# A change to a kernel

A Trainium2 kernel in raw Bass. Each change is traced through the code before it is run; then its result is given, and at the end why.

## The inputs

From the reference program:

~~~python
D_MODEL = 1024
BATCH = 1
SEQ = 512
DEPTH = 2
DEC_BATCH = 8
DEC_SEQ = 1
PAST_LEN = 4096
PAGE_SIZE = 128
CHUNK = 128
A_GROUPS = 4
D_A = D_MODEL // 2
A_GROUP_DIM = D_A // A_GROUPS
D_B = D_MODEL // 2
CONV_B_WIDTH = 3
D_C = D_MODEL // 2
CONV_C_WIDTH = 31
N_BRANCHES = 3
D_BR = D_MODEL // 2
D_IN = 2 * D_A + 3 * D_B + 2 * D_C + N_BRANCHES * D_MODEL
N_KEYS = 128
N_EXPERTS = N_KEYS * N_KEYS
PEER_HEADS = 8
PEER_TOPK = 16
D_KEY = 256
D_KEY_HALF = D_KEY // 2
PEER_BLOCK = 128
EPS = 1e-6
kernel_name = "gated_branch_chunkmlp_shortconv_conformer_peer_decode"
_drawn_inputs = setup_inputs
def setup_inputs(seed: int = 0) -> dict:
    key = jax.random.key(seed)
    ks = jax.random.split(key, 30)
    f32 = jnp.float32
    nrm = lambda k, shape, s: jax.random.normal(k, shape, f32) * s
    return {
        "x_prompt": nrm(ks[0], (BATCH, SEQ, D_MODEL), 1.0),
        "x_sample": nrm(ks[1], (DEC_BATCH, DEC_SEQ, D_MODEL), 1.0),
        "c_prompt": nrm(ks[2], (BATCH, D_MODEL), 1.0),
        "c_sample": nrm(ks[3], (DEC_BATCH, D_MODEL), 1.0),
        "state_conv_b": nrm(ks[4], (DEPTH, DEC_BATCH, CONV_B_WIDTH - 1, D_B), 0.5),
        "state_conv_c": nrm(ks[5], (DEPTH, DEC_BATCH, CONV_C_WIDTH - 1, D_C), 0.5),
        "norm_g": 1.0 + nrm(ks[6], (DEPTH, 2, D_MODEL), 0.1),
        "final_g": 1.0 + nrm(ks[7], (D_MODEL,), 0.1),
        "ada_w": nrm(ks[8], (DEPTH, D_MODEL, 6 * D_MODEL), 0.5 * D_MODEL ** -0.5),
        "ada_b": nrm(ks[9], (DEPTH, 6 * D_MODEL), 0.05),
        "w_in": nrm(ks[10], (DEPTH, D_MODEL, D_IN), D_MODEL ** -0.5),
        "ln_a_g": 1.0 + nrm(ks[11], (DEPTH, D_A), 0.1),
        "ln_a_b": nrm(ks[12], (DEPTH, D_A), 0.1),
        "w_spatial": nrm(ks[13], (DEPTH, A_GROUPS, CHUNK, CHUNK), CHUNK ** -0.5),
        "b_spatial": 1.0 + nrm(ks[14], (DEPTH, A_GROUPS, CHUNK), 0.1),
        "conv_b_w": nrm(ks[15], (DEPTH, CONV_B_WIDTH, D_B), CONV_B_WIDTH ** -0.5),
        "conv_c_w": nrm(ks[16], (DEPTH, CONV_C_WIDTH, D_C), CONV_C_WIDTH ** -0.5),
        "conv_c_b": nrm(ks[17], (DEPTH, D_C), 0.1),
        "ln_c_g": 1.0 + nrm(ks[18], (DEPTH, D_C), 0.1),
        "ln_c_b": nrm(ks[19], (DEPTH, D_C), 0.1),
        "w_branch": nrm(ks[20], (DEPTH, N_BRANCHES, D_BR, D_MODEL), D_BR ** -0.5),
        "w_out": nrm(ks[21], (DEPTH, D_MODEL, D_MODEL), D_MODEL ** -0.5),
        "peer_w_query": nrm(ks[22], (DEPTH, D_MODEL, PEER_HEADS * D_KEY), D_MODEL ** -0.5),
        "peer_sub_keys": nrm(ks[23], (DEPTH, PEER_HEADS, 2, N_KEYS, D_KEY_HALF), D_KEY_HALF ** -0.5),
        "peer_u": nrm(ks[24], (DEPTH, N_EXPERTS, D_MODEL), D_MODEL ** -0.5),
        "peer_v": nrm(ks[25], (DEPTH, N_EXPERTS, D_MODEL), PEER_HEADS ** -0.5),
    }
def setup_inputs(seed=0):
    import zlib
    import numpy as np
    out = dict(_drawn_inputs(seed))
    spreads = {}
    factors = {'b_spatial': 2.833, 'ln_c_g': 2.865, 'ln_c_b': 3.403}
    for name, (base, spread) in spreads.items():
        noise = np.random.default_rng([zlib.crc32(name.encode()), seed]).standard_normal(out[name].shape)
        drawn = base * np.exp(spread * noise) if base else spread * noise
        out[name] = __import__('jax').numpy.asarray(drawn.astype(out[name].dtype))
    for name, factor in factors.items():
        out[name] = (out[name] * factor).astype(out[name].dtype)
    return out
~~~

## The kernel

This version passes the check below. Parts that the changes do not touch are left out, as marked.

~~~python
from contextlib import ExitStack
import concourse.bass as bass
from concourse import mybir
F32 = mybir.dt.float32
F32R = mybir.dt.float32r
U32 = mybir.dt.uint32
ALU = mybir.AluOpType
ACT = mybir.ActivationFunctionType
AX_X = mybir.AxisListType.X
P = 128
D = 1024
KC = D // P
SEQ = 512
NS = 8
T = SEQ + NS
HT = T // 2
H1P = SEQ - HT
NC = 1 + NS
# ... lines 19 to 22 left out
NMOD = 6 * KC
# ... lines 24 to 27 left out
GT = T - ND
RT_TOK, RT_N = 98, 4
# ... lines 30 to 38 left out
T_V, T_U, T_B, T_C, T_BB, T_BR, T_O, T_Q, T_EU, T_ED = 0, 4, 8, 16, 24, 28, 64, 72, 88, 216
NT = T_ED + NBLK
RAW_PER_SLOT = NT // 4
MIX, FIRST_UP = 5, HP // 4
MIXED = MIX * FIRST_UP
def mixed_tile(p):
    i, s = divmod(p, MIX)
# ... lines 46 to 51 stand in the diff
TILE_STEP = {4 * FIRST_BATCHES + n: (0, w) for n, w in enumerate(OWN_STEPS)}
for _l in range(1, DEPTH):
    TILE_STEP |= {4 * BATCHES * _l + n: (_l - 1, w) for n, w in enumerate(NEXT_STEPS)}
    TILE_STEP |= {4 * BATCHES * _l + len(NEXT_STEPS) + n: (_l, w) for n, w in enumerate((GAP_1,) * 4 + OWN_STEPS[4:])}
assert len(OWN_STEPS) + len(NEXT_STEPS) == NMOD and sorted(TILE_STEP) == list(range(4 * FIRST_BATCHES, NMOD * DEPTH))
# ... lines 57 to 59 left out
def before(g):
    n = RAW_TILES.index(g)
    return RAW_TILES[n - 2] if n >= 2 else None
def loads_at(l, w):
    return [g for g in RAW_TILES if TILE_STEP[g][0] == l and TILE_STEP.get(before(g)) == (l, w - 1)]
def loads_first(l):
    return [g for g in RAW_TILES if TILE_STEP[g][0] == l and (before(g) is None or TILE_STEP[before(g)][0] < l)]
# ... lines 67 to 101 left out
    def link(self, ins):
        self.do(ins)
        self.settle()
# ... lines 105 to 110 left out
def build(nc, stream, x_t, c_t, final_g, ada_params, params, hist_b, hist_c, sub_keys,
# ... lines 112 to 115 left out
    rows_v = stream.rearrange("l n p k m -> (l n p) (k m)")
    hid_elems = hid_tok.rearrange("p j t -> (p j t)").unsqueeze(1)
    stream = stream.rearrange("l n p k m -> (l n) p k m")
    with ExitStack() as ctx:
        def sb(stack, name, shape, dt=F32):
            return stack.enter_context(nc.sbuf_tensor(name, shape, dt))
        def sem(name):
            return ctx.enter_context(nc.semaphore(name))
# ... lines 124 to 126 left out
        a_hi = sb(ctx, "a_hi", [P, KC * T], F32R)
        a_lo = sb(ctx, "a_lo", [P, KC * T], F32R)
        x = sb(ctx, "x", [P, KC, T])
        par = sb(ctx, "par", [P, NPAR])
        ada_par = sb(ctx, "ada_par", [P, DEPTH, NMOD + 2 * KC])
        ada_row = sb(ctx, "ada_row", [NC, 512])
        cond_silu = sb(ctx, "cond_silu", [P, KC, NC])
        mod = sb(ctx, "mod", [P, NMOD, NC])
        mod_scale = sb(ctx, "mod_scale", [P, 2, KC, NC])
# ... lines 136 to 154 left out
        rstd = sb(trunk, "rstd", [P, T])
        merged = sb(trunk, "merged", [P, KC, T])
# ... lines 157 to 244 left out
        pg = ctx.enter_context(nc.psum_tensor("pg", [P, 2, 2, 512], F32))
        pm = ctx.enter_context(nc.psum_tensor("pm", [P, 4, 512], F32))
        raw_in = [sem(f"raw_in{s}") for s in range(4)]
        cond_in, x_in, fin_in, ada_par_in = sem("cond_in"), sem("x_in"), sem("fin_in"), sem("ada_par_in")
        first_in = [sem(f"first_in{b}") for b in range(FIRST_BATCHES)]
# ... lines 250 to 256 left out
        ada_used, ada_row_ready, ada_prod, mod_taken = (sem(n) for n in ("ada_used", "ada_row_ready", "ada_prod", "mod_taken"))
        sq_ready, sq_used = sem("sq_ready"), sem("sq_used")
        std_ready, nb_ready, hi_of_nb, a_part = (sem(n) for n in ("std_ready", "nb_ready", "hi_of_nb", "a_part"))
# ... lines 260 to 292 left out
        counts_from_one = [mod_taken, lo_ready, *pg_free, s_prod, s_copied, *hid_out, *g_out, g_free, rt_ready, rt_prod]
        counts_from_two = [g_prod]
        own_act, own_dve, own_pool = sem("own_act"), sem("own_dve"), sem("own_pool")
# ... lines 296 to 298 left out
        def act_chunk(t, k, h):
            return t[:, k * T + h * HT:k * T + (h + 1) * HT]
        def ring(hi, slot):
            return (w_hi if hi else w_lo)[:, slot]
        def gated_parts(g):
            if g % 2:
                return tuple(t[:, 0:4 * ND].rearrange("p (j t) -> p j t", j=4) for t in (a_hi, a_lo))
# ... lines 306 to 308 left out
        def bank(d):
            return pg[:, d // 2, d % 2] if d < 4 else pm[:, d - 4]
# ... lines 311 to 314 left out
        def samples(t):
            return t[:, :].rearrange("p (k t) -> p k t", k=KC)[:, :, SEQ:T]
        first_tiles = [raw[:, :, :, :], *(t[:, 0:4 * KC * P].rearrange("p (s k m) -> p s k m", s=4, k=KC) for t in (
            merged[:, :, :].rearrange("p k t -> p (k t)"), ys[:, :, :, :].rearrange("p b c t -> p (b c t)"))), last_first[:, :, :, :]]
        gap_tiles = [t[:, 0:KC * P].rearrange("p (k m) -> p k m", k=KC) for z in range(2) for t in (
            hid_in01[:, z].rearrange("p j t -> p (j t)"), gate_in01[:, z].rearrange("p b x -> p (b x)"))]
# ... lines 321 to 326 stand in the diff
        @block.sync
        def _(sp):
            for count in counts_from_one:
                sp.sem_inc(count, 1)
            for count in counts_from_two:
# ... lines 332 to 343 stand in the diff
            for l in range(DEPTH):
                if l == 0:
                    sp.dma_start(fin_g[:, :], final_g).then_inc(fin_in, 16)
                    sp.wait_ge(ada_used, 4)
                for s in range(4):
                    if l:
                        sp.wait_ge(lo_ready, l * NT + (s - 3) + 1)
                    load(l, NMOD + s, s)
                with sp.Fori(1, T_Q // 4) as i:
                    for s in range(4):
                        sp.wait_ge(lo_ready, l * NT + i * 4 + (s - 3) + 1)
                        load(l, i * 4 + (NMOD + s), s)
                for n in range(T_Q, T_EU + 8):
                    sp.wait_ge(lo_ready, l * NT + (n - 3) + 1)
                    load(l, NMOD + (mixed_tile(n - T_Q) if n < T_Q + MIXED else n), n % 4)
                with sp.Fori(0, NBLK // 4) as i:
                    for s in range(4):
                        sp.wait_ge(lo_ready, l * NT + i * 4 + (T_EU + 8 + s - 3) + 1)
                        load(l, i * 4 + (NMOD + T_EU + 8 + s), s)
                        sp.wait_ge(hid_ready, l * NBLK + i * 4 + (s + 1))
                        sp.dma_start(hidden_dram[:, bass.ds(i * 4 + s, 1), :].rearrange("p o t -> p (o t)"), hid[:, s, 0:ND]).then_inc(hid_out[s], 16)
                        sp.dma_start(hid_tok[:, bass.ds(i * 4 + s, 1), :].rearrange("p o t -> p (o t)"), hid[:, s, ND:T]).then_inc(hid_out[s], 16)
                with sp.Fori((T_ED + 8) // 4, NT // 4) as i:
                    for s in range(4):
                        sp.wait_ge(lo_ready, l * NT + i * 4 + (s - 3) + 1)
                        load(l, i * 4 + (NMOD + s), s)
            for k in range(KC):
                sp.wait_ge(y_fin, k + 1)
                sp.dma_start(y_out[:, k, :], x[:, k, :]).then_inc(y_done, 16)
            sp.wait_ge(y_done, KC * 16)
        @block.gpsimd
        def _(pool):
# ... lines 376 to 387 left out
            own.settle()
            pool.sem_inc(consts, 1)
            own.restart()
            for l in range(DEPTH):
# ... lines 392 to 397 stand in the diff
                    pool.dma_start(glu_s[:, c, :, 0:WC - 1], hist_c[bass.ds(l, 1)].rearrange(
                        "o p c s w -> p (o c) s w")[:, c]).then_inc(par_in, 16)
                    pool.dma_start(cin_s[:, c, :, 0:WB - 1], hist_b[bass.ds(l, 1)].rearrange(
                        "o p c s w -> p (o c) s w")[:, c]).then_inc(par_in, 16)
                if l == 0:
                    pool.wait_ge(ada_used, 4 * FIRST_BATCHES)
# ... lines 404 to 416 left out
                pool.dma_start(v_out[bass.ds(l, 1)].rearrange("o s d -> (o s) d"), v_tok[P - NS:P, 4, :]).then_inc(early_out, 16)
# ... lines 418 to 429 left out
                own.link(pool.tensor_scalar(ys[:, 2, c, 0:SEQ], glu[:, c, 0:SEQ], w_c[:, c, 0:1],
                                            p_("conv_c_b")[:, c:c + 1], ALU.mult, ALU.add))
                for k in range(1, WC):
                    own.link(pool.tensor_scalar(pool_tmp[:, :], glu[:, c, k:k + SEQ], w_c[:, c, k:k + 1], None, ALU.mult))
                    own.link(pool.tensor_tensor(ys[:, 2, c, 0:SEQ], ys[:, 2, c, 0:SEQ], pool_tmp[:, :], ALU.add))
# ... lines 435 to 448 left out
                def one_lo(n):
                    pool.wait_ge(one_hi_ready, l * NSUB + (n + 1))
                    g = g_lo[:, n * GS:(n + 1) * GS].unsqueeze(2).to_broadcast([P, GS, P])
                    own.link(pool.tensor_tensor(one_j[:, n % 2, 1], one_j[:, n % 2, 1].bitcast(F32), g, ALU.mult))
# ... lines 453 to 472 left out
        def _(act):
            own = Steps(act, own_act)
            def split(l, q, k):
                s = k % 4
                act.wait_ge(raw_in[s], (l * RAW_PER_SLOT + q + (1 + k // 4)) * 16)
                act.copy(ring(True, s), raw[:, s]).then_inc(hi_ready, 1)
            def read_product(l, m, g, dst, func, **kw):
                act.wait_ge(prod, l * NM + m)
                for h in range(2):
                    own.do(act.activation(dst(h), pg[:, g % 2, h, 0:HT], func, **kw))
                own.settle()
                act.sem_inc(pg_free[g % 2], 1)
            def square(l, base, n):
                k = n if base else UPDATE_ORDER[n]
                if n >= 2:
                    act.wait_ge(sq_used, l * (2 * KC) + (base * KC + n - 1))
                if l and base == 0:
                    act.wait_ge(x_upd, (l - 1) * KC + n + 1)
                    if n == 0:
                        act.wait_ge(x_smp, l)
                act.activation(sq[:, n % 2, :], x[:, k, :], ACT.Square).then_inc(sq_ready, 1)
            def std(l, base, scale):
                act.wait_ge(sq_used, l * (2 * KC) + (base + 1) * KC)
                for h in range(2):
                    act.activation(rstd[:, h * HT:(h + 1) * HT], pm[:, h, 0:HT], ACT.Sqrt, bias=eps_t[:, 0:1], scale=scale).then_inc(std_ready, 1)
            def prepare_roots():
                act.activation(root_of_one[:, 0:1], ones[:, 0:1], ACT.Sqrt)
            def ada_rows(b):
                act.wait_ge(ada_used, 4 * (b + 1))
                own.link(act.copy(ada_row[:, :], ada_bank(b)[0:NC, :]))
                act.sem_inc(ada_row_ready, 1)
            def load_ada(g):
                layer, n = divmod(g, NMOD)
                act.sem_inc(passed, 1)
                z = RAW_TILES.index(g) % 2
                act.dma_start(ada_raw[:, z], stream[layer * (NMOD + NT) + n]).then_inc(ada_in[z], 16)
            def load_gap(l, n):
                act.sem_inc(passed, 1)
                act.dma_start(gap_tiles[n], stream[l * (NMOD + NT) + 4 * FIRST_BATCHES + n]).then_inc(gap_in, 16)
            def ada_before(l, w):
                for g in loads_at(l, w):
                    act.wait_ge(ada_used, before(g) + 1)
                    load_ada(g)
            def ada_after(l, w):
                for b in batches_at(l, w):
                    ada_rows(b)
            def modulate(l, w):
                shift = 3 * KC * w
                nth = (l * 2 + w) * (KC + 1)
                def prompt(k, n):
# ... lines 523 to 531 stand in the diff
            act.wait_ge(consts, 1)
            own.link(act.activation(cond_silu[:, :, :], cond[:, :, :], ACT.Silu))
            act.sem_inc(silu_ready, 1)
# ... lines 535 to 560 stand in the diff
                    for g in loads_first(l):
                        load_ada(g)
                own.restart()
                act.wait_ge(trunk_init, l + 1)
                for t in range(5):
                    if t < 4:
                        act.wait_ge(v_prod, l * 4 + (t + 1))
                    else:
# ... lines 569 to 581 stand in the diff
                act.sem_inc(u_ready, 1)
                for c in range(BC):
                    n = T_B + 2 * c
                    ada_before(l, n)
# ... lines 586 to 589 left out
                    split(l, 1, 8 + 2 * c)
                    ada_after(l, n)
                    ada_before(l, n + 1)
                    act.wait_ge(prod, l * NM + (n + 2))
                    split(l, 1, 8 + 2 * c + 1)
                    ada_after(l, n + 1)
                for c in range(BC):
                    n = T_C + 2 * c
                    ada_before(l, n)
                    ada_before(l, n + 1)
# ... lines 600 to 602 left out
                    split(l, 1, 16 + 2 * c)
                    if c == 0:
                        act.wait_ge(vt_prod, l + 1)
                        for g in range(BC):
                            own.do(act.copy(vs_t[:, g, :], pm[:, 0, g * P + P - NS:g * P + P]))
# ... lines 608 to 610 left out
                    split(l, 1, 16 + 2 * c + 1)
                for c in range(BC):
                    ada_before(l, T_BB + c)
                    act.wait_ge(prod, l * NM + (T_BB + c + 1))
                    split(l, 7, c)
                    ada_after(l, T_BB + c)
                own.restart()
                def merged_hi(ks):
                    for k in ks:
                        act.wait_ge(merged_ready, l * KC + (k + 1))
                        act.copy(a_hi[:, k * T:(k + 1) * T], merged[:, k, :]).then_inc(mhi_ready, 1)
                act.wait_ge(early_out, (l + 1) * (16 * (2 + BC)))
                act.wait_ge(src_ready, l * 3 + 2)
                for b in range(3):
                    for step in range(12):
                        n = T_BR + 12 * b + step
                        ada_before(l, n)
# ... lines 628 to 641 left out
                        split(l, 0, n + 4)
                        ada_after(l, n)
                        if step == 2:
                            act.wait_ge(src_ready, l * 3 + (b + 1))
                            own.link(act.copy(y_hi[:, :, :], ys[:, b, :, :]))
# ... lines 647 to 654 left out
                        if b == 1 and step == 10:
                            act.wait_ge(c_sqsum, (l + 1) * BC)
                            for h in range(2):
                                own.do(act.activation(rstd[:, h * HT:(h + 1) * HT], pm[:, 2 + h, 0:HT], ACT.Sqrt,
# ... lines 659 to 706 left out
                def split_m(m):
                    act.wait_ge(raw_in[m % 4], (l * RAW_PER_SLOT + (1 + m // 4)) * 16)
                    act.copy(ring(True, m % 4), raw[:, m % 4]).then_inc(hi_ready, 1)
# ... lines 710 to 738 left out
                for block in range(FIRST_UP, NBLK):
# ... lines 740 to 748 left out
                    if block < G_FROM:
# ... lines 750 to 755 left out
                        if k == PIECES - 1 and t:
                            act.wait_ge(rt_prod, l * RT_N + t + 1)
                            own.link(act.copy(rt[:, :, (t - 1) * RT_TOK:t * RT_TOK],
                                              pm[:, 0, 0:3 * RT_TOK].rearrange("p (c t) -> p c t", c=3)))
                            act.sem_inc(rt_ready, 1)
                        if block == G_FROM - 1:
                            own.link(act.copy(g_hi[:, :], rt[:, 2, :]))
# ... lines 763 to 795 left out
            for n in range(KC):
                square(DEPTH, 0, n)
            std(DEPTH, 0, 1.0 / D)
        @block.vector
        def _(dve):
            own = Steps(dve, own_dve)
            tt = dve.tensor_tensor
            def split(l, m, s):
                dve.wait_ge(hi_ready, l * NT + m + 1)
                tt(ring(False, s), raw[:, s], ring(True, s).bitcast(F32), ALU.subtract).then_inc(lo_ready, 1)
# ... lines 806 to 810 left out
            def spread(t, n, size):
                return t.unsqueeze(2).to_broadcast([t.shape[0], t.shape[1], n])
            def root(nth):
                for h in range(2):
                    dve.wait_ge(std_ready, nth * 2 + h + 1)
# ... lines 816 to 847 stand in the diff
                dve.sem_inc(mod_taken, 1)
            def ada_taken(l, w):
                for b in batches_at(l, w - 2):
                    take_ada(b)
            def scale_of(l, w):
                at = KC + 3 * KC * w
                own.link(dve.tensor_scalar(mod_scale[:, w], mod[:, at:at + KC, :], 1.0, None, ALU.add))
                own.link(tt(mod_scale[:, w], mod_scale[:, w], spread(ada_par[:, l, NMOD + w * KC:NMOD + (w + 1) * KC], NC, KC), ALU.mult))
            dve.wait_ge(consts, 1)
# ... lines 857 to 871 stand in the diff
                for t in range(5):
                    dve.wait_ge(v_gelu, l * 5 + (t + 1))
                    own.link(dve.bn_stats(v_stat[:, t, :], v_tok[:, t, :]))
                    own.link(dve.bn_aggr(v_mv[:, t, :], v_stat[:, t, :]))
                dve.sem_inc(v_stats, 1)
                dve.wait_ge(par_in, (l + 1) * (16 * (1 + 2 * BC)))
                for s in range(4):
                    split(l, 4 + s, s)
                dve.wait_ge(v_std, l + 1)
                own.link(dve.reciprocal(v_rstd[:, :], v_rstd[:, :]))
                for c in range(BC):
                    ada_taken(l, T_U + c)
                    for t in ((0, 1), (2, 3), (4,), ())[c]:
                        own.do(dve.tensor_scalar(v_tok[:, t, :], v_tok[:, t, :], v_mv[:, t, 0:1], v_rstd[:, t:t + 1],
                                                 ALU.subtract, ALU.mult))
                    own.settle()
                    if c >= 2:
                        wide = p_(("ln_a_g", "ln_a_b")[c - 2]).unsqueeze(1).to_broadcast([P, 5, 512])
                        own.link(tt(v_tok[:, :, :], v_tok[:, :, :], wide, (ALU.mult, ALU.add)[c - 2]))
                    split(l, T_B + c, c)
                dve.sem_inc(v_ready, 1)
                def times_factor(l, n, c, wide, narrow, w, count):
# ... lines 894 to 896 left out
                    own.do(tt(wide[:, c, w - 1:w - 1 + HT], pg[:, g, 0, 0:HT], fac[:, c % 2, 0:HT], ALU.mult))
                    own.do(tt(wide[:, c, w - 1 + HT:w - 1 + SEQ], pg[:, g, 1, 0:H1P], fac[:, c % 2, HT:SEQ], ALU.mult))
                    own.do(tt(narrow[:, c, :, w - 1], pg[:, g, 1, H1P:HT], fac[:, c % 2, SEQ:T], ALU.mult))
# ... lines 900 to 902 left out
                for c in range(BC):
                    n = T_B + 2 * c
                    split(l, n + 4, 0 if c % 2 == 0 else 2)
# ... lines 906 to 908 left out
                    split(l, n + 5, 1 if c % 2 == 0 else 3)
                dve.sem_inc(cin_ready, 1)
                w_b = p_("conv_b").rearrange("p (c w) -> p c w", c=BC)
                def conv_b(c):
                    own.link(dve.tensor_scalar(ys[:, 0, c, 0:SEQ], cin[:, c, 0:SEQ], w_b[:, c, 0:1], None, ALU.mult))
                    for k in range(1, WB):
                        own.link(dve.scalar_tensor_tensor(out=ys[:, 0, c, 0:SEQ], in0=cin[:, c, k:k + SEQ], scalar=w_b[:, c, k:k + 1],
                                                          in1=ys[:, 0, c, 0:SEQ], op0=ALU.mult, op1=ALU.add))
                def conv_b_samples():
                    for c in range(BC):
                        own.do(tt(prod_s[:, c], cin_s[:, c], w_b[:, c, :].unsqueeze(1).to_broadcast([P, NS, WB]), ALU.mult))
                    own.settle()
                    for c in range(BC):
                        own.do(dve.tensor_reduce(ys[:, 0, c, SEQ:T], prod_s[:, c], AX_X, ALU.add))
                    own.settle()
                def mix(l, g, first):
                    dve.wait_ge(mix_prod, l * BC + (first + 1))
                    own.link(tt(mix_t[:, :].rearrange("p (c t) -> p c t", c=4), pm[:, g, :].rearrange("p (c t) -> p c t", c=4),
                                p_("b_s")[:, g * P:(g + 1) * P].unsqueeze(1).to_broadcast([P, 4, P]), ALU.add))
                    own.do(tt(ys[:, 1, g, 0:SEQ], mix_t[:, :], ys[:, 1, g, 0:SEQ], ALU.mult))
                    own.do(dve.tensor_scalar(tmp8[:, :], vs_t[:, g, :], p_("w_s00")[:, g:g + 1], p_("b_s")[:, g * P:g * P + 1],
                                             ALU.mult, ALU.add))
                    own.settle()
                    own.link(tt(ys[:, 1, g, SEQ:T], ys[:, 1, g, SEQ:T], tmp8[:, :], ALU.mult))
                dve.wait_ge(u_ready, l + 1)
                for c in range(BC):
                    n = T_C + 2 * c
                    split(l, n + 4, 0 if c % 2 == 0 else 2)
                    conv_b(c)
                    times_factor(l, n + 1, c, glu, glu_s, WC, 4 + c)
                    split(l, n + 5, 1 if c % 2 == 0 else 3)
# ... lines 940 to 949 left out
                def conv_c(n):
                    for c, k in [taps.pop(0) for _ in range(min(n, len(taps)))]:
                        if k == 0:
                            own.link(dve.tensor_scalar(ys[:, 2, c, 0:SEQ], glu[:, c, 0:SEQ], w_c[:, c, 0:1],
                                                       p_("conv_c_b")[:, c:c + 1], ALU.mult, ALU.add))
# ... lines 955 to 961 left out
                for c in range(BC):
                    take(l, T_BB + c + 1)
                    ada_taken(l, T_BB + c)
                    for h in range(2):
                        s_ = slice(h * HT, (h + 1) * HT)
                        own.do(tt(ys[:, 0, c, s_], pg[:, c % 2, h, 0:HT], ys[:, 0, c, s_], ALU.mult))
                    release(c)
                    split(l, T_BB + 4 + c, c)
# ... lines 970 to 972 left out
                def centre_c():
                    dve.wait_ge(c_sum, l + 1)
                    for h in range(2):
                        own.do(dve.tensor_scalar(mean[:, h * HT:(h + 1) * HT], pm[:, h, 0:HT], 1.0 / 512, None, ALU.mult))
                    own.settle()
                    for c in range(BC):
                        own.do(tt(ys[:, 2, c, :], ys[:, 2, c, :], mean[:, :], ALU.subtract))
                    own.settle()
                    dve.sem_inc(c_cent, 1)
                def normalise_c():
                    dve.wait_ge(c_std, l + 1)
                    own.link(dve.reciprocal(rstd[:, :], rstd[:, :]))
                    for c in range(BC):
                        own.do(tt(ys[:, 2, c, :], ys[:, 2, c, :], rstd[:, :], ALU.mult))
                    own.settle()
                    dve.sem_inc(c_norm, 1)
                def merged_lo(ks):
                    for k in ks:
                        dve.wait_ge(mhi_ready, l * KC + (k + 1))
                        tt(a_lo[:, k * T:(k + 1) * T], merged[:, k, :], a_hi[:, k * T:(k + 1) * T].bitcast(F32), ALU.subtract
                           ).then_inc(mlo_ready, 1)
                dve.wait_ge(early_out, (l + 1) * (16 * (2 + BC)))
                for b in range(3):
                    for step in range(12):
                        n = T_BR + 12 * b + step
                        if not (step < 4 or 6 <= step < 10):
# ... lines 999 to 1001 left out
                            for d in (2 * q, 2 * q + 1):
# ... lines 1003 to 1005 left out
                                for h in range(2):
                                    s_ = slice(h * HT, (h + 1) * HT)
                                    own.do(tt(merged[:, d, s_] if b == 0 else sig[:, d % 4, s_], pg[:, m % 2, h, 0:HT],
                                              sig[:, d % 4, s_], ALU.mult))
# ... lines 1010 to 1012 left out
                            for d in (2 * q, 2 * q + 1) if b else ():
                                own.link(tt(merged[:, d, :], merged[:, d, :], sig[:, d % 4, :], ALU.add))
# ... lines 1015 to 1017 left out
                        split(l, n + 4, step % 4)
                        ada_taken(l, n)
                        if step == 2:
                            dve.wait_ge(yhi_ready, l * 3 + (b + 1))
                            own.link(tt(y_lo[:, :, :], ys[:, b, :, :], y_hi[:, :, :].bitcast(F32), ALU.subtract))
# ... lines 1023 to 1038 left out
                for k in range(KC):
                    gate = mod[:, 2 * KC + k, :]
                    take(l, M_O + k + 1)
                    own.do(tt(tmp8[:, :], pg[:, k % 2, 1, H1P:HT], gate[:, 1:NC], ALU.mult))
                    for h, a, b_, ta, tb in PARTS:
                        own.do(dve.scalar_tensor_tensor(out=x[:, k, ta:tb], in0=pg[:, k % 2, h, a:b_], scalar=gate[:, 0:1],
                                                        in1=x[:, k, ta:tb], op0=ALU.mult, op1=ALU.add))
                    own.settle()
                    own.link(tt(x[:, k, SEQ:T], x[:, k, SEQ:T], tmp8[:, :], ALU.add))
                    release(k)
                    dve.sem_inc(x_mid, 1)
                    split(l, T_O + 4 + k, k % 4)
# ... lines 1051 to 1056 stand in the diff
                    scale_of(l + 1, 0)
                own.restart()
                def tops_of(l, i, s):
                    dve.wait_ge(s_copied, l * HP + i * 4 + (s + 1) + 1)
# ... lines 1061 to 1077 left out
                for p in range(MIXED):
                    i, place = divmod(p, MIX)
                    split(l, T_Q + 4 + p, p % 4)
# ... lines 1081 to 1092 left out
                def route_piece(t, k):
                    n = RT_TOK if t else P
                    at = t - 1 if t else RT_N
                    r = slice(0, n)
                    shape = [n, HEADS, TOPK, TOPK]
                    iota16 = iota_f[r, 0:TOPK].unsqueeze(1).to_broadcast([n, P, TOPK])
                    def of_tile(a):
                        return a[r, at].rearrange("p (h z) k -> p h z k", z=2)
# ... lines 1101 to 1104 left out
                    if k == 0:
                        v = of_tile(top_v)
                        own.link(tt(cand[r].rearrange("p h (a b) -> p h a b", a=TOPK),
                                    v[:, :, 0, :].unsqueeze(3).to_broadcast(shape), v[:, :, 1, :].unsqueeze(2).to_broadcast(shape), ALU.add))
# ... lines 1109 to 1116 left out
                    if k == 5:
                        own.link(tt(expo[r], best[r], best[r, :, 0:1].to_broadcast([n, HEADS, TOPK]), ALU.subtract))
# ... lines 1119 to 1125 left out
                    if k in (6, 8):
                        z = (k - 6) // 2
                        own.link(tt(eq[r], iota16, pos_f[r, z, :].unsqueeze(2).to_broadcast([n, P, TOPK]), ALU.is_equal))
                    if k in (7, 9):
# ... lines 1130 to 1133 left out
                        own.link(tt(e4, e4, of_tile(top_i)[:, :, z, :].unsqueeze(2).to_broadcast(shape), ALU.mult))
                        own.link(dve.tensor_reduce(picked[r, z, :], eq[r], AX_X, ALU.add))
                    if k == 10:
                        dve.wait_ge(e_out, l * ROUTED + (t + 1))
                        own.link(dve.tensor_reduce(esum[r], expo[r], AX_X, ALU.add))
                        own.link(dve.reciprocal(esum[r], esum[r]))
                        own.link(tt((picked[r, 2, :] if t else gate_tok[:, :]).rearrange("p (h k) -> p h k", h=HEADS), expo[r],
                                    esum[r].unsqueeze(2).to_broadcast([n, HEADS, TOPK]), ALU.mult))
# ... lines 1142 to 1176 left out
                def add_row(k):
                    v = rows[:, k % ROWS, :]
                    dve.wait_ge(row_in[k % ROWS], row_turns(l, k) * 16)
                    if k == 0:
                        dve.tensor_scalar(acc_tok[:, :], v, coef[:, 0:1], None, ALU.mult).then_inc(row_used, 1)
                    else:
                        dve.wait_ge(row_used, l * PICKS + k + ROWS)
                        dve.scalar_tensor_tensor(out=acc_tok[:, :], in0=v, scalar=coef[:, k:k + 1], in1=acc_tok[:, :],
                                                 op0=ALU.mult, op1=ALU.add).then_inc(row_used, 1)
                def weigh(q):
                    a = slice(q * BATCH, (q + 1) * BATCH)
                    dve.wait_ge(elem_in[q], (l + 1) * (16 * BATCH))
                    own.link(tt(coef[:, a], hid_pick[:, a], gate_tok[:, a], ALU.mult))
                for block in range(FIRST_UP, NBLK):
# ... lines 1191 to 1198 left out
                    split(l, T_EU + 4 + block, block % 4)
                    if block == G_FROM - 1:
                        dve.wait_ge(rt_ready, (l + 1) * RT_N + 1)
                        dve.wait_ge(ghi_of_picks, l + 1)
                        own.link(tt(g_lo[:, :], rt[:, 2, :], g_hi[:, :].bitcast(F32), ALU.subtract))
# ... lines 1204 to 1212 left out
                for block in range(NBLK):
                    g, j = divmod(block, 4)
                    if block + 4 < NBLK:
                        split(l, T_ED + 4 + block, j)
# ... lines 1217 to 1226 left out
                if l + 1 < DEPTH:
                    split(l + 1, 0, 0)
                    split(l + 1, 1, 1)
                    own.do(dve.tensor_scalar(base_v[:, :], base_v[:, :], float((NMOD + NT) * P), None, ALU.add))
                for n, d in enumerate(UPDATE_ORDER):
                    dve.wait_ge(down_done, l * KC + n + 1)
                    dve.scalar_tensor_tensor(out=x[:, d, 0:SEQ], in0=bank(d)[:, 0:SEQ], scalar=mod[:, 5 * KC + d, 0:1],
                                             in1=x[:, d, 0:SEQ], op0=ALU.mult, op1=ALU.add).then_inc(x_upd, 1)
                    if n == 1:
                        dve.wait_ge(smp_prod, l + 1)
                        own.link(tt(tmp64[:, :, :], pm[:, 0, 0:KC * 32].rearrange("p (d t) -> p d t", d=KC)[:, :, 32 - NS:32],
                                    mod[:, 5 * KC:6 * KC, 1:NC], ALU.mult))
                        own.link(tt(x[:, :, SEQ:T], x[:, :, SEQ:T], tmp64[:, :, :], ALU.add))
# ... lines 1240 to 1242 left out
            root(2 * DEPTH)
            for k in range(KC):
                dve.scalar_tensor_tensor(out=x[:, k, :], in0=x[:, k, :], scalar=fin_g[:, k:k + 1], in1=rstd[:, :],
                                         op0=ALU.mult, op1=ALU.mult).then_inc(y_fin, 1)
        @block.tensor
        def _(pe):
# ... lines 1249 to 1259 left out
            def chunk(k, h):
                return act_chunk(a_hi, k, h), act_chunk(a_lo, k, h)
            def product(parity, s, rhs, ks=range(KC)):
                outs = [pg[:, parity, h, 0:HT] for h in range(2)]
                for n, k in enumerate(ks):
                    mm = both(outs, (w_hi[:, s, k, :], w_lo[:, s, k, :]), [rhs(n, h) for h in range(2)], n == 0, n == len(ks) - 1)
                mm.then_inc(prod, 1)
            def square_sum(l, base, k):
                pe.wait_ge(sq_ready, l * (2 * KC) + (base * KC + k + 1))
                for h in range(2):
                    mm = pe.matmul(pm[:, h, 0:HT], ones[:, :], sq[:, k % 2, h * HT:(h + 1) * HT], start=k == 0, stop=k == KC - 1)
# ... lines 1271 to 1279 stand in the diff
                b, s = divmod(g, 4)
                if in_gap(g):
                    pe.wait_ge(gap_in, g // NMOD * 64)
                    tile = gap_tiles[s]
# ... lines 1284 to 1287 left out
                if s == 0:
                    pe.wait_ge(mod_taken, b)
                for k in range(KC):
                    mm = pe.matmul(ada_bank(b)[0:NC, s * P:(s + 1) * P], cond_silu[:, k, :], tile[:, k, :],
                                   start=k == 0, stop=k == KC - 1)
                mm.then_inc(ada_used, 1)
            def ada_turn(b):
                pe.wait_ge(ada_row_ready, b + 1)
                pe.sem_inc(passed, 1)
                for s in range(4):
                    mm = pe.transpose(ada_bank(b)[:, s * NC:(s + 1) * NC], ada_row[:, s * P:(s + 1) * P], ident[0:NC, 0:NC])
                mm.then_inc(ada_prod, 1)
            def ada_step(l, w):
                for b in batches_at(l, w - 1):
                    ada_turn(b)
                for g in tiles_at(l, w):
                    ada_tile(g)
            pe.wait_ge(consts, 1)
# ... lines 1306 to 1317 stand in the diff
                    for n in range(KC):
                        square_sum(l, 0, n)
                    ada_step(l, GAP_1)
                def v_parts(t, k):
                    t0 = t * P if t < 4 else T - P
                    tok = slice(k * T + t0, k * T + t0 + P)
                    hi, lo = w_hi[:, :, k, :], w_lo[:, :, k, :]
                    out = pm[:, t % 4, :]
                    pe.matmul(out, a_hi[:, tok], hi, start=k == 0, stop=False)
                    pe.matmul(out, a_hi[:, tok], lo, start=False, stop=False)
                    return pe.matmul(out, a_lo[:, tok], hi, start=False, stop=k == KC - 1)
                weights(l, 3)
                pe.wait_ge(std_ready, l * 4 + 2)
                for k in range(KC):
                    pe.wait_ge(a_part, l * (2 * KC) + k + 1)
                    for t in range(4):
# ... lines 1334 to 1339 stand in the diff
                    mm = v_parts(4, k)
                mm.then_inc(prod, 4)
                pe.wait_ge(v_gelu, l * 5 + 4)
                pe.sem_inc(passed, 1)
                if l == 0:
                    ada_step(l, T_V + 3)
                for w in range(T_U, T_C):
                    weights(l, w)
                    if w == T_U + 1:
                        pe.wait_ge(mod_taken, l * BATCHES + FIRST_BATCHES + (2 if l else 1))
# ... lines 1350 to 1354 left out
                pe.wait_ge(mod_taken, l * BATCHES + (FIRST_BATCHES + 3) + 1)
# ... lines 1356 to 1379 left out
                for b in range(3):
                    for step in range(12):
# ... lines 1382 to 1407 left out
                        if b == 1 and step == 9:
                            pe.wait_ge(mod_taken, (l + 1) * BATCHES + 1)
# ... lines 1410 to 1414 left out
                for ks in (range(4), range(4, 6), range(6, KC)):
                    for s in range(2):
# ... lines 1417 to 1419 left out
                        for k in ks:
                            pe.wait_ge(mlo_ready, l * KC + k + 1)
                            mm = both([pg[:, s, h, 0:HT] for h in range(2)], (w_hi[:, s, k, :], w_lo[:, s, k, :]),
# ... lines 1423 to 1440 left out
                def scores(l, i, s):
# ... lines 1442 to 1448 left out
                    pe.matmul(pm[:, b + 1, 0:P], q_t[:, s % 2, ND:T], k, start=True, stop=True).then_inc(s_prod, 1)
# ... lines 1450 to 1461 left out
                if l + 1 < DEPTH:
                    pe.wait_ge(mod_taken, (l + 1) * BATCHES + FIRST_BATCHES + 1)
# ... lines 1464 to 1548 left out
def _lay_out(i, np):
    L = DEPTH
# ... lines 1551 to 1557 left out
    stream = np.empty((L, NMOD + NT, P, KC, P), np.float32)
# ... lines 1559 to 1622 left out
~~~

## The check

Each version is built for the chip and then run in the instruction-level simulator with its race detector on. The run must end, and the outputs must be finite and agree with the reference within bounds. A version can fail by a data race, a semaphore race, a deadlock, NaN or inf, wrong values, a read of memory that it has not written, or a refusal by the build. The simulator fills memory that was never written with NaN and refuses most reads of bytes that still belong to an earlier tile.

## Change 1, to the kernel above

~~~diff
--- before.py
+++ after.py
@@ -46,6 +46,7 @@
     return T_Q + 4 * i + s if s < 4 else T_EU + i
 BATCHES = NMOD // 4
 FIRST_BATCHES = 2 * KC // 4
+FIRST_ORDER = (2, 3, 0, 1)
 OWN_STEPS = (3, 3, 4, 5, *range(6, 14), *range(T_BB, T_BR), *range(T_BR, T_BR + 16))
 GAP_1, GAP_2 = T_V + 1, T_O + KC
 NEXT_STEPS = (*range(T_BR + 24, T_O + 2), GAP_2, GAP_2)
@@ -321,6 +322,8 @@
         def in_gap(g):
             return TILE_STEP.get(g, (0, 0))[1] == GAP_1
         def ada_bank(b):
+            if b < FIRST_BATCHES:
+                return pg[:, b // 2, b % 2]
             return pg[:, 1, 0] if in_gap(4 * b) else pm[:, 2 + b % 2]
         PARTS = ((0, 0, HT, 0, HT), (1, 0, H1P, HT, SEQ))
         block = ctx.enter_context(nc.Block())
@@ -332,12 +335,11 @@
                 sp.sem_inc(count, 2)
             sp.sem_inc(row_used, ROWS)
             sp.dma_start(cond[:, :, :], c_t).then_inc(cond_in, 16)
-            for b in range(FIRST_BATCHES):
-                sp.dma_start(first_tiles[b], stream[4 * b:4 * b + 4].rearrange("n p k m -> p n k m")).then_inc(first_in[b], 16)
+            for b, n in enumerate(FIRST_ORDER):
+                sp.dma_start(first_tiles[b], stream[4 * n:4 * n + 4].rearrange("n p k m -> p n k m")).then_inc(first_in[b], 16)
                 if b == 0:
+                    sp.dma_start(x[:, :, :], x_t).then_inc(x_in, 16)
                     sp.dma_start(ada_par[:, :, :], ada_params).then_inc(ada_par_in, 16)
-                if b == 1:
-                    sp.dma_start(x[:, :, :], x_t).then_inc(x_in, 16)
             def load(l, r, s):
                 sp.dma_start(raw[:, s], stream[bass.ds(l * (NMOD + NT) + r, 1)].rearrange("o p k m -> p (o k) m")
                              ).then_inc(raw_in[s], 16)
@@ -392,6 +394,8 @@
                 if l:
                     pool.wait_ge(x_upd, l * KC)
                     pool.wait_ge(x_smp, l)
+                else:
+                    pool.wait_ge(first_in[FIRST_BATCHES - 1], 16)
                 pool.sem_inc(passed, 1)
                 pool.dma_start(par[:, :], params[bass.ds(l, 1)].rearrange("o p n -> p (o n)")).then_inc(par_in, 16)
                 for c in range(BC):
@@ -523,9 +527,22 @@
                     act.wait_ge(nb_ready, nth + n)
                     act.activation(a_hi[:, k * T:k * T + SEQ], merged[:, k, 0:SEQ], ACT.Identity, bias=mod[:, shift + k, 0:1]
                                    ).then_inc(hi_of_nb, 1)
+                def of_samples(n):
+                    act.wait_ge(nb_ready, nth + n)
+                    act.copy(samples(a_hi), merged[:, :, SEQ:T]).then_inc(hi_of_nb, 1)
+                if l == 0 and w == 0:
+                    act.wait_ge(mod_taken, FIRST_BATCHES)
+                    for k in range(4):
+                        prompt(k, k + 1)
+                    ada_rows(3)
+                    act.wait_ge(mod_taken, FIRST_BATCHES + 1)
+                    for k in range(4, KC):
+                        if k == 6:
+                            of_samples(KC + 1)
+                        prompt(k, k + 1)
+                    return
                 prompt(0, 1)
-                act.wait_ge(nb_ready, nth + 2)
-                act.copy(samples(a_hi), merged[:, :, SEQ:T]).then_inc(hi_of_nb, 1)
+                of_samples(2)
                 for k in range(1, KC):
                     prompt(k, k + 2)
             act.wait_ge(cond_in, 16)
@@ -535,26 +552,24 @@
             own.restart()
             for l in range(DEPTH):
                 if l == 0:
+                    act.wait_ge(x_in, 16)
+                    square(l, 0, 0)
+                    square(l, 0, 1)
+                    ada_rows(0)
+                    for n in range(2, KC):
+                        square(l, 0, n)
+                    std(l, 0, 1.0 / D)
                     for g in loads_first(0):
                         load_ada(g)
-                    ada_rows(0)
                     ada_rows(1)
-                    act.wait_ge(x_in, 16)
-                    for n in range(4):
-                        square(l, 0, n)
+                    for k in range(4):
+                        split(l, 0, k)
                     ada_rows(2)
-                    for n in range(4, KC):
-                        square(l, 0, n)
-                    split(l, 0, 0)
-                    split(l, 0, 1)
-                    ada_rows(3)
-                    split(l, 0, 2)
-                    split(l, 0, 3)
                 else:
                     prepare_roots()
                     for n in range(KC):
                         square(l, 0, n)
-                std(l, 0, 1.0 / D)
+                    std(l, 0, 1.0 / D)
                 modulate(l, 0)
                 ada_after(l, GAP_1)
                 if l:
@@ -569,13 +584,18 @@
                         act.wait_ge(prod, l * NM + 4)
                     own.link(act.activation(v_tok[:, t, :], pm[:, t % 4, :], ACT.Gelu_apprx_tanh))
                     act.sem_inc(v_gelu, 1)
+                freed = loads_at(l, T_U)
                 for k in range(4):
                     split(l, 1, k)
+                    if freed and k % 2:
+                        act.wait_ge(ada_used, before(freed[k // 2]) + 1)
+                        load_ada(freed[k // 2])
                 act.wait_ge(v_stats, l + 1)
                 own.link(act.activation(v_rstd[:, :], v_mv[:, :, 1], ACT.Sqrt, bias=eps_t[:, 0:1]))
                 act.sem_inc(v_std, 1)
                 for c in range(BC):
-                    ada_before(l, T_U + c)
+                    if c:
+                        ada_before(l, T_U + c)
                     read_product(l, T_U + c + 1, c, lambda h, c=c: ys[:, 1, c, h * HT:(h + 1) * HT], ACT.Gelu_apprx_tanh)
                     split(l, 2, c)
                     ada_after(l, T_U + c)
@@ -816,32 +836,60 @@
                     own.do(dve.reciprocal(rstd[:, h * HT:(h + 1) * HT], rstd[:, h * HT:(h + 1) * HT]))
                 own.settle()
             def norm(l, w):
-                root(l * 2 + w)
                 at = 3 * KC * w
                 nth = (l * 2 + w) * (KC + 1)
                 def scaled(k):
                     dve.scalar_tensor_tensor(out=merged[:, k, 0:SEQ], in0=x[:, k, 0:SEQ], scalar=mod_scale[:, w, k, 0:1],
                                              in1=rstd[:, 0:SEQ], op0=ALU.mult, op1=ALU.mult).then_inc(nb_ready, 1)
-                def low(k):
-                    dve.wait_ge(hi_of_nb, nth + (k + 2 if k else 1))
+                def low(k, n):
+                    dve.wait_ge(hi_of_nb, nth + n)
                     dve.scalar_tensor_tensor(out=a_lo[:, k * T:k * T + SEQ], in0=merged[:, k, 0:SEQ], scalar=mod[:, at + k, 0:1],
                                              in1=a_hi[:, k * T:k * T + SEQ].bitcast(F32), op0=ALU.add, op1=ALU.subtract).then_inc(a_part, 1)
+                of_samples = merged[:, :, SEQ:T]
+                def scaled_samples():
+                    own.link(tt(of_samples, x[:, :, SEQ:T], rstd[:, SEQ:T].unsqueeze(1).to_broadcast([P, KC, NS]), ALU.mult))
+                    own.link(tt(of_samples, of_samples, mod_scale[:, w, :, 1:NC], ALU.mult))
+                def shifted_samples():
+                    own.link(tt(of_samples, of_samples, mod[:, at:at + KC, 1:NC], ALU.add))
+                    dve.sem_inc(nb_ready, 1)
+                def low_samples(n):
+                    dve.wait_ge(hi_of_nb, nth + n)
+                    own.link(tt(samples(a_lo), of_samples, samples(a_hi).bitcast(F32), ALU.subtract))
+                if l == 0 and w == 0:
+                    for k in range(4):
+                        scaled(k)
+                        if k:
+                            split(l, k - 1, k - 1)
+                    take_ada(2)
+                    scaled(4)
+                    low(0, 1)
+                    split(l, 3, 3)
+                    for k in range(1, 4):
+                        low(k, k + 1)
+                        scaled(k + 4)
+                    scaled_samples()
+                    take_ada(3)
+                    shifted_samples()
+                    low(4, 5)
+                    low(5, 6)
+                    low_samples(7)
+                    low(6, 8)
+                    low(7, 9)
+                    return
                 scaled(0)
-                of_samples = merged[:, :, SEQ:T]
-                own.link(tt(of_samples, x[:, :, SEQ:T], rstd[:, SEQ:T].unsqueeze(1).to_broadcast([P, KC, NS]), ALU.mult))
-                own.link(tt(of_samples, of_samples, mod_scale[:, w, :, 1:NC], ALU.mult))
-                own.link(tt(of_samples, of_samples, mod[:, at:at + KC, 1:NC], ALU.add))
-                dve.sem_inc(nb_ready, 1)
+                scaled_samples()
+                shifted_samples()
                 scaled(1)
                 scaled(2)
-                dve.wait_ge(hi_of_nb, nth + 2)
-                own.link(tt(samples(a_lo), of_samples, samples(a_hi).bitcast(F32), ALU.subtract))
+                low_samples(2)
                 for k in range(KC):
-                    low(k)
+                    low(k, k + 2 if k else 1)
                     if k + 3 < KC:
                         scaled(k + 3)
             def take_ada(b):
                 layer, n = divmod(b, BATCHES)
+                if b < FIRST_BATCHES:
+                    n = FIRST_ORDER[b]
                 dve.wait_ge(ada_prod, b + 1)
                 own.link(tt(mod[:, 4 * n:4 * n + 4, :], ada_bank(b)[:, 0:4 * NC].rearrange("p (m c) -> p m c", c=NC),
                             spread(ada_par[:, layer, 4 * n:4 * n + 4], NC, 4), ALU.add))
@@ -857,15 +905,15 @@
             dve.wait_ge(ada_par_in, 16)
             for l in range(DEPTH):
                 if l == 0:
-                    for b in range(FIRST_BATCHES - 1):
-                        take_ada(b)
-                    split(l, 0, 0)
-                    split(l, 1, 1)
-                    take_ada(FIRST_BATCHES - 1)
+                    take_ada(0)
+                    dve.wait_ge(x_in, 16)
+                    root(0)
+                    take_ada(1)
                     scale_of(l, 0)
-                    dve.wait_ge(x_in, 16)
-                split(l, 2, 2)
-                split(l, 3, 3)
+                else:
+                    split(l, 2, 2)
+                    split(l, 3, 3)
+                    root(l * 2)
                 norm(l, 0)
                 ada_taken(l, GAP_1 + 2)
                 own.restart()
@@ -1051,6 +1099,7 @@
                     ada_taken(l, T_O + k)
                 own.restart()
                 scale_of(l, 1)
+                root(l * 2 + 1)
                 norm(l, 1)
                 ada_taken(l, GAP_2 + 2)
                 if l + 1 < DEPTH:
@@ -1271,9 +1320,9 @@
                 mm.then_inc(sq_used, 1)
             def first_ada(b):
                 pe.wait_ge(first_in[b], 16)
-                if b >= 2:
-                    pe.wait_ge(mod_taken, b)
                 for k in range(KC):
+                    if b == 3 and k == KC // 2:
+                        ada_turn(2)
                     mm = pe.matmul(ada_bank(b)[0:NC, :], cond_silu[:, k, :], first_tiles[b][:, :, k, :], start=k == 0, stop=k == KC - 1)
                 mm.then_inc(ada_used, 4)
             def ada_tile(g):
@@ -1306,12 +1355,15 @@
             pe.wait_ge(silu_ready, 1)
             for l in range(DEPTH):
                 if l == 0:
-                    for b in range(FIRST_BATCHES):
-                        first_ada(b)
-                        ada_turn(b)
-                        if b in (1, 2):
-                            for n in range(4 * b - 4, 4 * b):
-                                square_sum(l, 0, n)
+                    first_ada(0)
+                    for n in range(KC):
+                        square_sum(l, 0, n)
+                        if n == 3:
+                            ada_turn(0)
+                    first_ada(1)
+                    first_ada(2)
+                    ada_turn(1)
+                    first_ada(3)
                 else:
                     pe.wait_ge(x_upd, (l - 1) * KC + 2)
                     pe.wait_ge(x_smp, l)
@@ -1334,6 +1386,8 @@
                         mm = v_parts(t, k)
                         if k == KC - 1:
                             mm.then_inc(v_prod, 1)
+                    if l == 0 and k == 0:
+                        ada_turn(3)
                 ada_step(l, GAP_1 + 1)
                 pe.wait_ge(v_gelu, l * 5 + 1)
                 for k in range(KC):
~~~

### Trace

1. Hunks in order.
- `FIRST_ORDER = (2, 3, 0, 1)`: new constant for which mod tiles each of the first four batches holds.
- `ada_bank`: batches 0..3 move from `pm[:, 2 + b % 2]` to `pg[:, b // 2, b % 2]`, four separate banks.
- SP: first tiles are loaded in `FIRST_ORDER`; `x` is loaded right after batch 0.
- Pool: at layer 0 it waits on `first_in[3]` before the `par` DMA.
- ACT `modulate`: new path for `l == 0 and w == 0`, with `ada_rows(3)` inside it.
- ACT start: squares, `ada_rows(0..2)`, four splits and `std` are reordered.
- ACT after the gelus: `loads_at(l, T_U)` is issued between splits; `ada_before` is skipped for c = 0.
- DVE `norm`: `root` is hoisted out; new first path; `take_ada` maps n through `FIRST_ORDER`.
- DVE start: `take_ada(0)`, `root(0)`, `take_ada(1)`, `scale_of`.
- PE `first_ada`: the `mod_taken` wait goes; `ada_turn(2)` sits inside batch 3.
- PE start: `first_ada(0)`, squares with `ada_turn(0)` at n = 3, `first_ada(1)`, `first_ada(2)`, `ada_turn(1)`, `first_ada(3)`; `ada_turn(3)` is in the v loop.

2. Mapping. Batch 0 loads tiles 8..11 and batch 1 tiles 12..15. `take_ada` writes `mod[:, 4 * n:4 * n + 4]` with n = 2, 3, so columns 8..15. `scale_of(0, 0)` reads `mod[:, at:at + KC]` with at = 8, and it follows `take_ada(1)`. Batches 2 and 3 give columns 0..7, the shifts. Data and columns agree.

3. `mod_taken` starts at 1 (`counts_from_one`). After `take_ada(2)` it is 4 and after `take_ada(3)` it is 5. ACT waits for 4 before `prompt(0..3)`, which read shift columns 0..3, and for 5 before columns 4..7. Both waits match.

4. Counts in the new `norm` path. `nb_ready`: `scaled(0..7)` give 1..8, `shifted_samples` gives 9. ACT waits k + 1 for each prompt and 9 for the samples. `hi_of_nb`: prompts 0..5 give 1..6, the samples 7, prompts 6 and 7 give 8 and 9. DVE waits `low(0,1)`, then 2..4, `low(4,5)`, `low(5,6)`, `low_samples(7)`, `low(6,8)`, `low(7,9)`. The totals stay KC + 1 = 9, so the layer offsets `nth` hold.

5. Do the PE's t = 4 tokens see the sample columns? `low_samples` is linked before `low(6)` and `low(7)`, and the PE waits `a_part` up to 8 before `v_parts(4, k)`. The sample columns of `a_hi` are ordered too, since `low_samples` waited for `hi_of_nb` 7.

6. Does the start deadlock? ACT's `ada_rows(0)` needs `ada_used` 4, from `first_ada(0)`. The PE reaches n = 3 after `sq_ready` 4, and ACT issues squares 2 and 3 after `ada_rows(0)` on `sq_used` 1 and 2. The PE's `ada_turn(1)` needs `ada_row_ready` 2, set after `ada_used` 8. `ada_turn(2)` needs 3, set after the four splits and `ada_used` 12. The splits wait for `raw_in`, whose loads SP issues after `ada_used` 4. `ada_turn(3)` needs `ada_rows(3)`, after `prompt(3)` on `nb_ready` 4, and DVE has issued `scaled(3)` by then. No cycle appears in the printed lines.

7. PSUM. `first_ada(3)` is an open group in `pg[:, 1, 1]` while `ada_turn(2)` writes `pg[:, 1, 0]`: another bank, so the Trainium skill's PSUM rule, that a first matmul clears the bits of its own 2 KiB bank only, leaves the open sums alone. `ada_turn(3)` rewrites `pg[:, 1, 1]` after ACT copied it. The product into parity 1 at T_U + 1 waits `mod_taken` 5 at l = 0 (`l * BATCHES + FIRST_BATCHES + (2 if l else 1)`), so `take_ada(3)` has read its bank. Parity 0 held batches 0 and 1, taken before any `a_part`.

8. `merged` doubles as `first_tiles[1]`. `scaled(0)` follows `take_ada(1)`, hence `ada_prod` 2, hence `ada_turn(1)`, issued after `first_ada(1)`; the Trainium skill's TensorE page says matmuls start and complete in program order. The overwrite is ordered.

9. `ada_row` is the remaining shared buffer: one tile, `ada_row = sb(ctx, "ada_row", [NC, 512])`, with no parity. ACT writes it in `ada_rows(b)` after `act.wait_ge(ada_used, 4 * (b + 1))`. The PE reads it in `ada_turn(b)` after `pe.wait_ge(ada_row_ready, b + 1)`. What stops `ada_rows(b + 1)` from overwriting rows that `ada_turn(b)` still transposes? In `ada_rows` itself only the `ada_used` wait can, and only if the matmul that reaches 4 * (b + 2) is issued after `ada_turn(b)`.
- b = 0: `ada_rows(1)` waits 8, from `first_ada(1)`, issued after `ada_turn(0)` at n = 3. Ordered.
- b = 2: `ada_rows(3)` waits 16, from the last matmul of `first_ada(3)`, issued after `ada_turn(2)` at k = 4. Ordered.
- b = 1: `ada_rows(2)` waits 12, from `first_ada(2)`. The new PE order is `first_ada(2)` and then `ada_turn(1)`. So 12 is reached before the four transposes that read batch 1's rows. Not ordered by this wait.

10. Could another wait order b = 1? Between `ada_rows(1)` and `ada_rows(2)` ACT runs `split(l, 0, k)` for k = 0..3, each waiting only `raw_in[s]` for 16. Those DMAs follow `ada_used` 4 on SP. `own.link` settles ACT's own copies. `ada_prod` 2 reaches DVE, whose later `nb_ready` ACT first waits on in `modulate`, after `ada_rows(2)`. `pe.sem_inc(passed, 1)` is waited on by none of the printed ACT lines here. The removed order, `first_ada(b)` then `ada_turn(b)`, was what made `ada_used` 12 cover `ada_turn(1)`.

11. So ACT's copy into `ada_row` for batch 2 and the PE's transposes of batch 1's rows are unordered: a write after read across engines. The four splits usually give the PE time, so the values may come out right, but time is not an order and the race detector judges the order.

12. Remaining places. `freed` at l = 0 holds tiles 18 and 19, whose predecessors are 16 and 17 at step 3; ACT waits `ada_used` 17 and 18, which `ada_step(0, 3)` supplies after `v_gelu` 4. At l = 1 no tile has step 3, so `freed` is empty. Pool's added wait on `first_in[3]` only delays it. `root(l * 2 + 1)` before `norm(l, 1)` keeps its old index.

13. Weighing. Counts, banks and mapping close. The one fault is the single `ada_row`: `ada_rows(2)` is released by a matmul issued before `ada_turn(1)`, on every schedule without an ordering edge. Deadlock and wrong values have no support in the printed lines. The forecast is a data race on `ada_row` in SBUF between ACT and the PE, during the first layer's start.

Verdict before the run: it fails with a data race (chance of passing: 10 in 100).

### Result

The version failed with a data race.

~~~text
RaceCondition: Single-core race (core 0)
WRITE(ada_row) without proper synchronization with prior op READ(ada_row) which is PE instruction #45, but this WRITE is only synchronized with PE instructions through #44.
Prior Instruction I-18915 :  PE Matmult out=[dt.float32@pg_set+512:[[2048, 128], [1, 9]]] in=[dt.float32@ident_set:[[128, 9], [1, 9]], dt.float32@ada_row_set:[[512, 9], [1, 128]]] start_tensor_calc=True stop_tensor_calc=True is_transpose=True tile_size=(32, 128) tile_position=(0, 0) 
Current Instruction I-3519 : ACT TensorCopy wait:S[ada_used]>=12 out=[dt.float32@ada_row_set:[[512, 9], [1, 512]]] in=[dt.float32@pg_set+1024:[[2048, 9], [1, 512]]]  update:S[own_act]++1
~~~

## Trying a fix

Steps 9 to 11 found this fault. The WRITE is ACT's TensorCopy for `ada_rows(2)`, waiting `ada_used` 12. The READ is PE instruction #45, a transpose of `ada_turn(1)`, while ACT knows the PE only through #44. ACT must also wait `ada_prod` 2.

~~~diff
--- before.py
+++ after.py
@@ -565,4 +565,5 @@
                     for k in range(4):
                         split(l, 0, k)
+                    act.wait_ge(ada_prod, 2)
                     ada_rows(2)
                 else:
~~~

The last transpose of `ada_turn(1)` raises `ada_prod` to 2, so ACT's copy follows all four reads of `ada_row`. The PE order of the change stays. No cycle arises: `ada_turn(1)` needs only `ada_row_ready` 2, which ACT raises earlier, and `ada_turn(2)` cannot raise `ada_prod` to 3 before this wait. Batches 1 and 3 stay covered by `ada_used`. A second fault in the reordered start that the race hid is the main risk. Chance of passing: 84 in 100.

The patched version passed the check.

The patched version passed, which confirms the missing order; it was not run on a chip. The patch cures the fault and keeps the PE order of the change. It gives up only the overlap of ACT's copy for batch 2 with batch 1's transposes. "needs only `ada_row_ready` 2" names the turn's own wait: on its queue `ada_turn(1)` also stands behind `first_ada(2)`, which waits for `first_in[2]`. No other printed place needs mending.

## Why change 1 failed

A wait covers PE work only up to the matmul that increments, as the message shows. In the passing kernel `ada_turn(b)` stood right after `first_ada(b)`, so `ada_used` 12 also covered `ada_turn(1)`.

The Trainium skill says engines run in parallel and synchronize only through semaphores, so a chip is exposed: batch 2's rows could be transposed as batch 1's. Not run; the splits do not order it.

The trace in hindsight. Step 9 decided it: it tested `ada_rows(b + 1)` for b = 0, 1 and 2 against the PE issue order and found only b = 1 open; step 10 then found no other wait on ACT's way that orders the pair.

Step 12's "at l = 1 no tile has step 3" holds: layer 1's own tiles take their steps from `(GAP_1,) * 4 + OWN_STEPS[4:]`, which is 1 four times and then 6 or more, so `freed`, which needs predecessors at step 3, is empty. Step 6 rests partly on left-out lines. The race ended the first run before it could test that reading; the patched version keeps the PE order and ended its run, which supports it.

To carry over. When a change moves a read later on its queue, behind an increment that used to follow it, recheck every wait which that increment satisfies and which also guarded the reuse of the bytes read.
